# A change to a kernel

A Trainium2 kernel in Tile. Each change is traced through the code before it is run; then its result is given, and at the end why.

## The inputs

From the reference program:

~~~python
D_MODEL = 2048
BATCH = 1
SEQ = 256
DEPTH = 1
MEM_LEN = 256
XA_HEADS = 4
XA_HEAD_DIM = D_MODEL // XA_HEADS
MIX_WIDTH = D_MODEL
POOL_WIDTH = MIX_WIDTH // 2
POOL_WINDOWS = (2, 4, 8, 16)
POOL_GROUP = POOL_WIDTH // len(POOL_WINDOWS)
DN_HEAD_DIM = 128
DN_WIDTH = MIX_WIDTH - POOL_WIDTH
DN_HEADS = DN_WIDTH // DN_HEAD_DIM
DN_CONV = 4
DN_CHUNK = 64
IN_WIDTH = POOL_WIDTH + 4 * DN_WIDTH + 2 * DN_HEADS
D_FF = 256 * ((8 * D_MODEL // 3 + 255) // 256)
FFN_CONV = 3
EPS = 1e-6
kernel_name = "hybrid_pool_deltanet_memxattn_convglu"
_drawn_inputs = setup_inputs
def setup_inputs(seed: int = 0) -> dict:
    key = jax.random.key(seed)
    ks = jax.random.split(key, 32)
    f32 = jnp.float32
    def nrm(i, shape, scale):
        return jax.random.normal(ks[i], shape, f32) * scale
    def gain(i, shape):
        return 1.0 + 0.02 * jax.random.normal(ks[i], shape, f32)
    dt = jnp.exp(jax.random.uniform(ks[7], (DEPTH, DN_HEADS), f32) * (math.log(0.1) - math.log(0.001)) + math.log(0.001))
    return {
        "x": nrm(0, (BATCH, SEQ, D_MODEL), 1.0),
        "mem": nrm(1, (BATCH, MEM_LEN, D_MODEL), 1.0),
        "mix_norm_g": gain(2, (DEPTH, D_MODEL)),
        "w_in": nrm(3, (DEPTH, D_MODEL, IN_WIDTH), D_MODEL ** -0.5),
        "w_pool": nrm(4, (DEPTH, len(POOL_WINDOWS), POOL_GROUP, POOL_GROUP), POOL_GROUP ** -0.5),
        "pool_scale": gain(5, (DEPTH, POOL_WIDTH)),
        "dn_conv_w": nrm(6, (DEPTH, DN_CONV, 3 * DN_WIDTH), DN_CONV ** -0.5),
        "dn_a_log": jnp.log(jax.random.uniform(ks[8], (DEPTH, DN_HEADS), f32, 1.0, 16.0)),
        "dn_dt_bias": dt + jnp.log(-jnp.expm1(-dt)),
        "dn_norm_g": gain(9, (DEPTH, DN_HEAD_DIM)),
        "w_mix_out": nrm(10, (DEPTH, MIX_WIDTH, D_MODEL), MIX_WIDTH ** -0.5),
        "xa_norm_g": gain(11, (DEPTH, D_MODEL)),
        "mem_norm_g": gain(12, (D_MODEL,)),
        "w_xq": nrm(13, (DEPTH, D_MODEL, D_MODEL), D_MODEL ** -0.5),
        "w_xkv": nrm(14, (DEPTH, D_MODEL, 2 * D_MODEL), D_MODEL ** -0.5),
        "w_xo": nrm(15, (DEPTH, D_MODEL, D_MODEL), D_MODEL ** -0.5),
        "ffn_norm_g": gain(16, (DEPTH, D_MODEL)),
        "w_gate": nrm(17, (DEPTH, D_MODEL, D_FF), D_MODEL ** -0.5),
        "w_up": nrm(18, (DEPTH, D_MODEL, D_FF), D_MODEL ** -0.5),
        "ffn_conv_w": nrm(19, (DEPTH, FFN_CONV, D_FF), FFN_CONV ** -0.5),
        "ffn_conv_b": nrm(20, (DEPTH, D_FF), 0.01),
        "w_down": nrm(21, (DEPTH, D_FF, D_MODEL), D_FF ** -0.5),
        "final_norm_g": gain(22, (D_MODEL,)),
    }
def setup_inputs(seed=0):
    import zlib
    import numpy as np
    out = dict(_drawn_inputs(seed))
    spreads = {}
    factors = {'mix_norm_g': 3.383,
     'pool_scale': 5.008,
     'dn_norm_g': 6.902,
     'xa_norm_g': 8.0,
     'mem_norm_g': 8.0,
     'ffn_norm_g': 14.463,
     'ffn_conv_b': 39.477,
     'final_norm_g': 7.99}
    for name, (base, spread) in spreads.items():
        noise = np.random.default_rng([zlib.crc32(name.encode()), seed]).standard_normal(out[name].shape)
        drawn = base * np.exp(spread * noise) if base else spread * noise
        out[name] = __import__('jax').numpy.asarray(drawn.astype(out[name].dtype))
    for name, factor in factors.items():
        out[name] = (out[name] * factor).astype(out[name].dtype)
    return out
~~~

## The kernel

This version passes the check below. Parts that the changes do not touch are left out, as marked.

~~~python
from contextlib import ExitStack
import numpy as np
import concourse.bacc as bacc
import concourse.bass as bass
import concourse.tile as tile
from concourse import mybir
from concourse.bass_utils import run_bass_kernel_spmd
F32 = mybir.dt.float32
F32R = mybir.dt.float32r
AF = mybir.ActivationFunctionType
ALU = mybir.AluOpType
AX = mybir.AxisListType
P = 128
D = 2048
T = 256
M = 256
KT = D // P
HEADS = 8
NFF = 44
EPS = 1e-6
PRM = {}
_n = 0
# ... lines 23 to 26 left out
NPRM = _n
CST = {}
# ... lines 29 to 32 left out
NCST = _n
def hybrid_trunk(ctx, tc, a, out):
    nc = tc.nc
    act, dve, pool, pe = nc.scalar, nc.vector, nc.gpsimd, nc.tensor
    per = ctx.enter_context(tc.tile_pool(name="per", bufs=1))
    pre = ExitStack()
    psg = pre.enter_context(tc.tile_pool(name="psg", bufs=3, space=bass.MemoryType.PSUM))
    psd = pre.enter_context(tc.tile_pool(name="psd", bufs=4, space=bass.MemoryType.PSUM))
    pss = pre.enter_context(tc.tile_pool(name="pss", bufs=1, space=bass.MemoryType.PSUM))
    st = pre.enter_context(tc.tile_pool(name="st", bufs=1, side="right"))
    small = [pss, "s", 1]
    def big(name, shape, dt):
        return per.tile(shape, dt, name=name, tag="big", bufs=3)
    def ev(name, n=T):
        return per.tile([P, n], F32, name=name, tag="ev", bufs=4)
    lanes = {}
    def job(lane, gen):
        lanes.setdefault(lane, []).append(gen)
    def advance(lane):
        while lanes.get(lane):
            try:
                next(lanes[lane][0])
                return
            except StopIteration:
                lanes[lane].pop(0)
    def pump(anchor):
        for lane in list(lanes):
            if lanes[lane]:
                with tc.issue_after(anchor.ins):
                    advance(lane)
    def drain(lane):
        while lanes.get(lane):
            advance(lane)
    prm = per.tile([P, NPRM], F32, name="prm")
    cst = per.tile([P, NCST], F32, name="cst")
    def pv(k, i=None, j=None):
        s, e = PRM[k]
        if i is None:
            return prm[:, s:e]
        return prm[:, s + i:s + (i + 1 if j is None else j)]
    def cv(k):
        s, e = CST[k]
        return cst[:, s:e]
    def split(hi, lo, src):
        act.copy(hi, src)
        return dve.tensor_tensor(lo, src, hi.bitcast(F32), ALU.subtract)
    def split_scaled(hi, lo, src, g):
        act.activation(hi, src, AF.Copy, scale=g)
        dve.scalar_tensor_tensor(lo, src, g, hi.bitcast(F32), ALU.mult, ALU.subtract)
    def load_raw(src, shape, name):
        r = st.tile(shape, F32, name=name, tag="raw", bufs=3)
        nc.sync.dma_start(r, src)
        return r
    last_split = [None]
    def wsplit(raw, n, name):
        shape = [P, n, raw.shape[2]]
        out_ = []
        for g in range(0, raw.shape[1], n):
            m = min(n, raw.shape[1] - g)
            hi = st.tile(shape, F32R, name=name + "h", tag="whi", bufs=4)
            lo = st.tile(shape, F32R, name=name + "l", tag="wlo", bufs=4)
            last_split[0] = split(hi[:, :m], lo[:, :m], raw[:, g:g + m])
            out_.append((hi, lo))
        return out_
    def unit(src, name, raw=None):
        if raw is None:
            raw = load_raw(src, [P, src.shape[1], P], name)
        gr = wsplit(raw, 8, name)
        return lambda k: (gr[k // 8][0][:, k % 8, :], gr[k // 8][1][:, k % 8, :])
    def gemm_part(ps, u, src, k0, n, tot):
        i = None
        for k in range(n):
            kk = k0 + k
            h, l = u(k)
            xt = src(kk)
            full = xt.rearrange("p s t -> p (s t)")
            if kk == tot - 1:
                pe.matmul(ps[:, T:], l, xt[:, 0, :], start=False, stop=False)
                i = pe.matmul(ps, h, full, start=False, stop=True)
            else:
                pe.matmul(ps, h, full, start=kk == 0, stop=False)
                i = pe.matmul(ps[:, T:], l, xt[:, 0, :], start=False, stop=False)
            if kk % 16 in (4, 9, 15):
                pump(i)
    def gemm(units, src, nks, name):
        ps = psg.tile([P, 512], F32, name=name, tag="g")
        k0 = 0
        for u, nk in zip(units, nks):
            gemm_part(ps, u, src, k0, nk, sum(nks))
            k0 += nk
        return ps
    def evac(ps, name):
        c = ev(name + "c")
        act.copy(c, ps[:, T:])
        o = ev(name + "m")
        dve.tensor_tensor(o, ps[:, :T], c, ALU.add)
        return o
    def colsum(ps, sqs):
        for t in range(2):
            for n, sq in enumerate(sqs):
                pe.matmul(ps[:, t:t + 1], sq[:, t * P:(t + 1) * P], cv("ones")[:, :1],
                          start=n == 0, stop=n == len(sqs) - 1)
    def rfinish(sums, r, rb, name):
        ms = per.tile([P, 2], F32, name=name + "ms")
# ... lines 137 to 144 left out
        pb = small[0].tile([P, 512], F32, name=name + "pb", tag=small[1], bufs=small[2])
        pe.matmul(pb[:, :T], cv("ones"), dg, start=True, stop=True)
        act.copy(rb, pb[:, :T])
    def rtiles(name, bcast=True):
        r = per.tile([P, 2], F32, name=name + "r")
        return r, per.tile([P, T], F32, name=name + "rb", tag="rb", bufs=2) if bcast else None
    def rnorm(sqs, name, bcast=True):
        r, rb = rtiles(name, bcast)
        def run():
            yield
            ps = small[0].tile([P, 512], F32, name=name + "ps", tag=small[1], bufs=small[2])
            colsum(ps, sqs)
            yield from rfinish(ps[:, :2], r, rb, name)
        return r, rb, run()
    with tc.tile_pool(name="dn", bufs=1, reuse_waits="tile") as dn:
        nc.sync.dma_start(prm, a["prm"])
        hT = big("hT", [P, KT, 2, T], F32R)
        xraw = [st.tile([P, 8, T], F32, name="xraw", tag="raw", bufs=3) for _ in range(2)]
        w0 = st.tile([P, KT, P], F32, name="w0", tag="raw", bufs=3)
        ba = dn.tile([P, KT, 16], F32, name="ba", tag="sq", bufs=1)
        def ld(dst, src, lo, hi):
            nc.sync.dma_start(dst[:, lo:hi], src[:, lo:hi])
# ... lines 167 to 175 left out
        xss = dn.tile([P, 4, T], F32, name="xss", tag="u4", bufs=2)
        bah = dn.tile([P, KT, 16], F32R, name="bah", tag="C", bufs=2)
        bal = dn.tile([P, KT, 16], F32R, name="bal", tag="C", bufs=2)
        hsrc = lambda k: hT[:, k]
        bps = psg.tile([P, 512], F32, name="bps", tag="g")
        ps0 = psg.tile([P, 512], F32, name="in_k", tag="g")
        u0 = [None, None]
        def first(ps, kt, h, l):
            full = hT[:, kt].rearrange("p s t -> p (s t)")
            if kt == KT - 1:
                pe.matmul(ps[:, T:], l, hT[:, kt, 0, :], start=False, stop=False)
                pe.matmul(ps, h, full, start=False, stop=True)
            else:
                pe.matmul(ps, h, full, start=kt == 0, stop=False)
                pe.matmul(ps[:, T:], l, hT[:, kt, 0, :], start=False, stop=False)
        for c in range(4):
# ... lines 192 to 197 left out
            if c == 0:
                pool.tensor_tensor(xss, xc, xc, ALU.mult)
            else:
                pool.tensor_tensor(xsq[:, c * 4:c * 4 + 4], xc, xc, ALU.mult)
                pool.tensor_tensor(xss, xss, xsq[:, c * 4:c * 4 + 4], ALU.add)
            if c % 2 == 1:
                g = c // 2
                hi = st.tile([P, 8, P], F32R, name="w0h", tag="whi", bufs=4)
                lo = st.tile([P, 8, P], F32R, name="w0l", tag="wlo", bufs=4)
# ... lines 207 to 211 left out
        xsum = ev("xsum")
        nc.sync.dma_start(cst, a["cst"])
        rx, rxb, rxrun = rnorm([xsum], "rx")
        sm = lambda name: dn.tile([P, HEADS, 2], F32, name=name)
        beta, sbA, rsA, sbeA, negA = (sm(n) for n in ("beta", "sbA", "rsA", "sbeA", "negA"))
        fl = lambda t: t.rearrange("p h t -> p (h t)")
        eg = dn.tile([P, 2, HEADS, 2], F32, name="eg")
        egc, egs = eg[:, 0], eg[:, 1]
        Dm = [dn.tile([P, 4, P], F32, name=f"Dm{p}") for p in range(4)]
        last_exp = [None]
        def decays():
            bc = dn.tile([16, T], F32, name="bc", tag="xp", bufs=3)
# ... lines 224 to 226 left out
            lps = pss.tile([P, 512], F32, name="lps", tag="s")
            for t in range(2):
                pe.transpose(lps[:, t * 16:(t + 1) * 16], bc[:, t * P:(t + 1) * P], cv("ident")[0:16, 0:16])
            lg = dn.tile([P, 2, 16], F32, name="lg")
# ... lines 231 to 238 left out
            alog = lg[:, :, 8:16].rearrange("p t h -> p h t")
            act.activation(beta, blog, AF.Exp, scale=-1.0)
            dve.tensor_scalar(beta, beta, 1.0, None, ALU.add)
            dve.reciprocal(beta, beta)
            ea = dn.tile([P, 8], F32, name="ea")
# ... lines 244 to 262 left out
            mgr = dn.tile([P, P], F32R, name="mgr", tag="ktok", bufs=1)
# ... lines 264 to 266 left out
            gps = pss.tile([P, 512], F32, name="gps", tag="s")
# ... lines 268 to 271 left out
            for q in range(4):
                gm = dn.tile([P, 4, P], F32, name="gm", tag="sq", bufs=1)
                for i in range(4):
                    dve.tensor_scalar(gm[:, i, :], cv("mle"), ggf[:, q * 4 + i:q * 4 + i + 1], None, ALU.mult)
                gh, gl = (dn.tile([P, 4, P], F32R, name=n, tag="C", bufs=2) for n in ("gh", "gl"))
# ... lines 277 to 279 left out
                dps = psd.tile([P, 512], F32, name="dps", tag="d")
                pe.matmul(dps, mgr, gh.rearrange("p i c -> p (i c)"), start=True, stop=False)
                pe.matmul(dps, mgr, gl.rearrange("p i c -> p (i c)"), start=False, stop=True)
                last_exp[0] = act.activation(Dm[q], dps.rearrange("p (i c) -> p i c", i=4), AF.Exp)
                pool.tensor_tensor(Dm[q], Dm[q], cv("mle").unsqueeze(1).to_broadcast([P, 4, P]), ALU.mult)
        job("dn", decays())
        lvl = cv("lvl").rearrange("p (l c) -> p l c", l=2)
        Yall = dn.tile([P, 16, P], F32, name="Yall")
        Y = [Yall[:, 4 * p:4 * p + 4] for p in range(4)]
        pool.memset(Yall, 0.0)
        kall = dn.tile([P, HEADS, T], F32, name="kall")
        pt = lambda name: psd.tile([P, 4, P], F32, name=name, tag="d")
        st4 = lambda name, tag=None, bufs=1: dn.tile([P, 4, P], F32, name=name, tag=tag or name, bufs=bufs)
        sm4 = lambda name: dn.tile([P, 4], F32, name=name, tag=name, bufs=2)
        junk = lambda: dn.tile([P, P], F32, name="junk", tag="vse", bufs=1)
        def conv_feature(ps, comp, h, dst, name):
            m = evac(ps, name)
            xp = dn.tile([P, T + 3], F32, name=name + "xp", tag="xp", bufs=3)
            pool.memset(xp[:, 0:3], 0.0)
            pool.tensor_tensor(xp[:, 3:], m, rxb, ALU.mult)
            base = (comp * HEADS + h) * 4
            act.activation(dst, xp[:, 0:T], AF.Copy, scale=pv("dn_conv", base))
            for k in range(1, 4):
                dve.scalar_tensor_tensor(dst, xp[:, k:k + T], pv("dn_conv", base + k), dst, ALU.mult, ALU.add)
        U = []
        def key_pair(p):
            if p % 2 == 0:
                U.append(dn.tile([P, 8, P], F32, name="U", tag="u4", bufs=2))
# ... lines 308 to 322 left out
            for j in range(4):
                act.activation(junk(), ktp[:, j], AF.Square, accum_out=kn[:, j:j + 1])
            c = slice(4 * p, 4 * p + 4)
            dve.tensor_scalar(kn, kn, EPS, None, ALU.add)
            sb = fl(sbA)[:, c]
            dve.reciprocal(sb, kn)
            dve.tensor_tensor(sb, sb, fl(beta)[:, c], ALU.mult)
            for j in range(4):
                dve.scalar_tensor_tensor(u4[:, j], raw[:, j], sb[:, j:j + 1], Dm[p][:, j], ALU.mult, ALU.mult)
            pool.tensor_tensor(fl(rsA)[:, c], kn, cv("half")[:, 8:12], ALU.pow)
            dve.tensor_tensor(fl(sbeA)[:, c], sb, fl(egs)[:, c], ALU.mult)
            yield
        scr = ctx.enter_context(tc.tile_pool(name="scr", bufs=1, space=bass.MemoryType.DRAM))
        inv_done = [False] * 4
        def inverses():
            us = scr.tile([P, 16, P], F32, name="us")
            for g in range(2):
                nc.sync.dma_start(us[:, g * 8:(g + 1) * 8, :], U[g])
            W = dn.tile([P, 16, 16], F32, name="W", tag="vse", bufs=1)
            for b in range(8):
                sl = slice(16 * b, 16 * b + 16)
                nc.sync.dma_start(W[sl], us[sl, :, sl].rearrange("r m c -> m r c"))
            V = dn.tile([P, 16, 16], F32, name="V", tag="ktok", bufs=1)
            pool.memset(V, 0.0)
            pool.memset(V.rearrange("p r c -> p (r c)")[:, ::17], 1.0)
            for j in range(15):
                n, w = j + 1, 15 - j
                tmp = dn.tile([P, n, w], F32, name="tmp", tag="Zc", bufs=1)
# ... lines 351 to 353 left out
            vs_ = scr.tile([P, 16, 16], F32, name="vscr")
            nc.sync.dma_start(vs_, V)
            for b in range(8):
                sl = slice(16 * b, 16 * b + 16)
                nc.sync.dma_start(Yall[sl, :, sl], vs_[sl].rearrange("m r c -> r m c"))
            for _ in range(20):
                yield
            for p in range(4):
                u4 = U[p // 2][:, (p % 2) * 4:(p % 2) * 4 + 4]
                for l in range(2):
                    C = st4("C", "C", 2)
                    pool.tensor_tensor(C, u4, lvl[:, l].unsqueeze(1).to_broadcast([P, 4, P]), ALU.mult)
                    Z = st4("Z", "sq")
                    dve.transpose(Z.rearrange("p j c -> p (j c)"), Y[p].rearrange("p j c -> p (j c)"))
# ... lines 368 to 385 left out
                Zc = dn.tile([P, 4, 64], F32, name="Zc", tag="Zc", bufs=1)
                act.copy(Zc[0:64], zp[0:64, :, 0:64])
                yield
                qp = psd.tile([P, 4, 64], F32, name="qp6", tag="d")
# ... lines 390 to 393 left out
                pp_ = psd.tile([P, 4, 64], F32, name="pp6", tag="d")
                for j in range(4):
                    pe.matmul(pp_[0:64, j], Zc[64:128, j], Y[p][64:128, j, 64:128], start=True, stop=True)
                act.activation(Y[p][0:64, :, 64:128], pp_[0:64], AF.Copy, scale=-1.0)
                inv_done[p] = True
        def delta_pair(p, q2, v2, z2):
            hs = (2 * p, 2 * p + 1)
            c = slice(4 * p, 4 * p + 4)
            sb, rs, sbe, neg, ec = (fl(t)[:, c] for t in (sbA, rsA, sbeA, negA, egc))
            kp = kall[:, 2 * p:2 * p + 2, :]
            def more(n):
                if p == 3:
                    for _ in range(n):
                        yield
# ... lines 408 to 418 left out
            dve.tensor_scalar(qn, qn, float(P), float(P) * EPS, ALU.mult, ALU.add)
            pool.tensor_tensor(sq_, qn, cv("half")[:, :4], ALU.pow)
            raw = pt("raw_kq")
            for j in range(4):
# ... lines 423 to 429 left out
            R = st4("R")
            for j in range(4):
                act.activation(R[:, j], vps[:, j], AF.Copy, scale=rs[:, j:j + 1])
            kps = psd.tile([P, 512], F32, name="kps", tag="d")
            for i in range(2):
                pe.transpose(kps[:, i * P:(i + 1) * P], kp[:, i, 0:P], cv("ident"))
            kt_ = dn.tile([P, 2, P], F32, name="ktok", tag="ktok", bufs=1)
# ... lines 437 to 442 left out
            wps = psd.tile([P, 2, P], F32, name="wps", tag="d")
# ... lines 444 to 446 left out
            vse = dn.tile([P, 2, P], F32, name="vse", tag="vse", bufs=1)
            for i in range(2):
                act.activation(vse[:, i], wps[:, i], AF.Copy, scale=sbe[:, 2 * i:2 * i + 1])
            for i in range(2):
                dve.tensor_scalar(vs[:, 2 * i], wps[:, i], sb[:, 2 * i:2 * i + 1], None, ALU.mult)
            yield
            yield
            sps = psd.tile([P, 2, P], F32, name="sps", tag="d")
            for i in range(2):
                pe.matmul(sps[:, i], kt_[:, i], vse[:, i], start=True, stop=True)
            S = dn.tile([P, 2, P], F32, name="S", tag="vse", bufs=1)
# ... lines 458 to 460 left out
            cps = psd.tile([P, 2, 2, P], F32, name="cps", tag="d")
            for i in range(2):
                for s_, t_ in enumerate((kp, q2)):
                    pe.matmul(cps[:, s_, i], t_[:, i, P:], S[:, i], start=True, stop=True)
            qse = dn.tile([P, 2, P], F32, name="qse", tag="ktok", bufs=1)
            for i in range(2):
                j = 2 * i + 1
                dve.scalar_tensor_tensor(R[:, j], cps[:, 0, i], neg[:, j:j + 1], R[:, j], ALU.mult, ALU.add)
                act.activation(qse[:, i], cps[:, 1, i], AF.Copy, scale=ec[:, j:j + 1])
            yield
            yield
            yield from more(2)
            w1 = psd.tile([P, 2, P], F32, name="w1", tag="d")
# ... lines 474 to 493 left out
            dve.tensor_scalar(f1, f1, 1.0 / P, EPS, ALU.mult, ALU.add)
            pool.tensor_tensor(f2, f1, cv("half")[:, :4], ALU.pow)
            dve.tensor_tensor(f2, f2, sq_, ALU.mult)
            for j in range(4):
# ... lines 498 to 509 left out
        def pool_out(n, mx, wp):
            for _ in range(6 + n):
                yield
            for o_ in range(2):
                wu = lambda k: (wp[:, 0, k, o_ * P:(o_ + 1) * P], wp[:, 1, k, o_ * P:(o_ + 1) * P])
                ps = psd.tile([P, 512], F32, name="pool", tag="d")
                gemm_part(ps, wu, lambda k: mx[k], 0, 2, 2)
                f = n * 2 + o_
                c = ev("pc")
                act.activation(c, ps[:, T:], AF.Copy, scale=pv("pool_scale", f))
                yt = ev("py")
                dve.scalar_tensor_tensor(yt, ps[:, :T], pv("pool_scale", f), c, ALU.mult, ALU.add)
                split(yT[:, f, 0, :], yT[:, f, 1, :], yt)
        def pool_group(n):
            wpr = load_raw(a["w_pool"][n], [P, 2, 256], "wp")
            wp = dn.tile([P, 2, 2, 256], F32R, name="wp", tag="u4", bufs=2)
            split(wp[:, 0], wp[:, 1], wpr)
            mx = [dn.tile([P, 2, T], F32R, name="mx", tag="C", bufs=2) for _ in range(2)]
            for c in range(2):
                f = n * 2 + c
                ps = gemm([unit(a["w_in"][f], "wi")], hsrc, [KT], "in_u")
                m = evac(ps, "u")
                A = dn.tile([P, T + 16], F32, name="pA", tag="xp", bufs=3)
                pool.memset(A[:, 0:16], 0.0)
                pool.tensor_tensor(A[:, 16:], m, rxb, ALU.mult)
                src = A
                for l in range(n + 1):
                    s = 1 << l
                    lo = 2 * s - 1
                    B = dn.tile([P, T + 16], F32, name="pB", tag="xp", bufs=3)
                    pool.tensor_tensor(B[:, lo:], src[:, lo:], src[:, lo - s:T + 16 - s], ALU.add)
                    src = B
                w = 2 << n
                mt = ev("mt")
                dve.scalar_tensor_tensor(mt, src[:, 16:], 1.0 / w, A[:, 16:], ALU.mult, ALU.subtract)
                m16 = dn.tile([P, 16], F32, name="m16", tag="m16", bufs=1)
                dve.tensor_tensor(m16, src[:, 16:32], cv("inv")[:, n * 16:(n + 1) * 16], ALU.mult)
                dve.tensor_tensor(mt[:, 0:16], m16, A[:, 16:32], ALU.subtract)
                split(mx[c][:, 0, :], mx[c][:, 1, :], mt)
            job("pool", pool_out(n, mx, wp))
        rm, rmb = rtiles("rm")
        mbox = []
        def memory():
            mT = big("mT", [P, KT, 2, T], F32R)
            mbox.append(mT)
            msum = dn.tile([P, 2], F32, name="msum")
            for c in range(2):
# ... lines 557 to 559 left out
                for k in range(8):
                    kt = c * 8 + k
                    split_scaled(mT[:, kt, 0, :], mT[:, kt, 1, :], raw[:, k, :], pv("mem_g", kt))
                    if k % 2 == 1:
                        act.activation(raw[:, k - 1:k + 1], raw[:, k - 1:k + 1], AF.Square)
                        yield
                        for j in ((1,) if k == 1 else (k - 1, k)):
                            pool.tensor_tensor(raw[:, 0], raw[:, 0], raw[:, j], ALU.add)
                        yield
                yield
                ps = pss.tile([P, 512], F32, name="mps", tag="s")
                colsum(ps, [raw[:, 0, :]])
                if c == 0:
                    dve.tensor_copy(msum, ps[:, :2])
                else:
                    dve.tensor_tensor(msum, ps[:, :2], msum, ALU.add)
            yield from rfinish(msum, rm, rmb, "rm")
        for h in range(HEADS):
            ps = ps0 if h == 0 else gemm([unit(a["w_in"][16 + h], "wi")], hsrc, [KT], "in_k")
            if h > 1:
                conv_feature(ps, 1, h, kall[:, h, :], "ck")
# ... lines 581 to 587 left out
        for p in range(4):
            q2, v2, z2 = (dn.tile([P, 2, T], F32, name=n, tag=n, bufs=b) for n, b in (("q2", 2), ("v2", 1), ("z2", 2)))
            for nm, fb, comp, dst in (("q", 8, 0, q2), ("v", 24, 2, v2)):
                for i in range(2):
                    h = 2 * p + i
                    ps = gemm([unit(a["w_in"][fb + h], "wi")], hsrc, [KT], "in_" + nm)
                    conv_feature(ps, comp, h, dst[:, i, :], "c" + nm)
            for i in range(2):
                ps = gemm([unit(a["w_in"][32 + 2 * p + i], "wi")], hsrc, [KT], "in_z")
                m = evac(ps, "z")
                pool.tensor_tensor(z2[:, i, :], m, rxb, ALU.mult)
            if yT is None:
                yT = big("yT", [P, KT, 2, T], F32R)
            job("dp", delta_pair(p, q2, v2, z2))
            if p == 1:
# ... lines 603 to 606 left out
        KV = big("KV", [P, 2, 16, T], F32)
        Kt = KV[:, 0]
        Vt = KV[:, 1].rearrange("p a b -> p (a b)").rearrange("p (m d) -> p m d", m=2)
        for f in range(16):
            ps = gemm([unit(a["w_k"][f], "wk")], lambda k: mT[:, k], [KT], "kk")
            if f == 0:
                drain("mem")
            m = evac(ps, "k")
            pool.tensor_tensor(Kt[:, f, :], m, rmb, ALU.mult)
        for n in range(4):
            pvs = [psd.tile([P, 512], F32, name="pvs", tag="d") for _ in range(2)]
            for kg in range(4):
                raw = load_raw(a["w_v"][n, kg], [P, 4, 512], "wv")
                gr = wsplit(raw, 2, "wv")
                for k in range(4):
                    kt = kg * 4 + k
                    h, l = gr[k // 2][0][:, k % 2, :], gr[k // 2][1][:, k % 2, :]
                    for m_ in range(2):
                        s = slice(m_ * P, (m_ + 1) * P)
                        pe.matmul(pvs[m_], mT[:, kt, 0, s], h, start=kt == 0, stop=False)
                        pe.matmul(pvs[m_], mT[:, kt, 0, s], l, start=False, stop=False)
                        i = pe.matmul(pvs[m_], mT[:, kt, 1, s], h, start=False, stop=kt == KT - 1)
                    if kt % 2 == 1:
                        pump(i)
            for m_ in range(2):
                act.activation(Vt[:, m_, n * 512:(n + 1) * 512], pvs[m_], AF.Copy, scale=rm[:, m_:m_ + 1])
        drain("dn")
        drain("dp")
        drain("pool")
    xp_ = ctx.enter_context(tc.tile_pool(name="xres", bufs=1, reuse_waits="tile"))
    xres = xp_.tile([P, KT, T], F32, name="xres")
    for c in range(2):
        nc.sync.dma_start(xres[:, c * 8:(c + 1) * 8, :], a["xT"][c])
    def residual(ps, f, sqa, name):
        dve.tensor_tensor(xres[:, f, :], ps[:, :T], xres[:, f, :], ALU.add)
        dve.tensor_tensor(xres[:, f, :], ps[:, T:], xres[:, f, :], ALU.add)
        if f == 0:
            act.activation(sqa, xres[:, f, :], AF.Square)
            return
        s = ev(name + "s")
        act.activation(s, xres[:, f, :], AF.Square)
        pool.tensor_tensor(sqa, sqa, s, ALU.add)
    def ssum(name, n=1):
        return [xp_.tile([P, T], F32, name=f"{name}{i}", tag=f"ssum{i}", bufs=1) for i in range(n)]
    sq2 = ssum("sq2")
    h2T = big("h2T", [P, KT, 2, T], F32R)
    for f in range(16):
        ps = gemm([unit(a["w_mix"][f], "wm")], lambda k: yT[:, k], [KT], "mix")
        residual(ps, f, sq2[0], "mix")
        split_scaled(h2T[:, f, 0, :], h2T[:, f, 1, :], xres[:, f, :], pv("xa_g", f))
    r2, _, r2run = rnorm(sq2, "r2", False)
    job("r", r2run)
    hc = [None]
    hps = []
    def stationary(f):
        j = f // 4
        if f == 0:
            hps.append(big("hP", [P, 2, KT, T], F32R))
            hps.append(big("hS", [P, 2, 4, 4, 2 * P], F32R))
        hP, hS = hps
        if f % 4 == 0:
            hc[0] = hq.tile([P, 4, T], F32, name="hc", tag="hc", bufs=2)
        h = hc[0]
        act.activation(h[:, f % 4, :], xres[:, f, :], AF.Copy, scale=pv("ffn_g", f))
        if f % 4 != 3:
            return
        split(hP[:, 0, 4 * j:4 * j + 4], hP[:, 1, 4 * j:4 * j + 4], h)
        a11, a12, a21, a22 = (h[:, k:k + 2, t * P:(t + 1) * P] for t in range(2) for k in (0, 2))
        ss = hq.tile([P, 4, 2, P], F32, name="ss", tag="ss", bufs=1)
        s5, s6, s7, s3 = (ss[:, w] for w in range(4))
        pool.tensor_tensor(s5, a21, a22, ALU.subtract)
        dve.tensor_tensor(s7, a11, a21, ALU.subtract)
        pool.tensor_tensor(s6, a11, s5, ALU.subtract)
        dve.tensor_tensor(s3, a12, s6, ALU.subtract)
        fl4 = ss.rearrange("p w k t -> p w (k t)")
        split(hS[:, 0, j], hS[:, 1, j], fl4)
    oT = big("oT", [P, KT, 2, T], F32R)
    with tc.tile_pool(name="xa", bufs=1, reuse_waits="tile") as xa:
        sc = xa.tile([P, 2], F32, name="sc")
        nsc = xa.tile([P, 2], F32, name="nsc")
        def attend(h, qh, ql):
            kf = Kt[:, h * 4:h * 4 + 4, :]
            kh, kl = (xa.tile([P, 4, M], F32R, name=n, tag=n, bufs=1) for n in ("kh", "kl"))
            split(kh, kl, kf)
            yield
            sps = psd.tile([P, 2, M], F32, name="scps", tag="d")
            for t in range(2):
                s = slice(t * P, (t + 1) * P)
                for d in range(4):
                    pe.matmul(sps[:, t], qh[:, d, s], kh[:, d, :], start=d == 0, stop=False)
                    pe.matmul(sps[:, t], qh[:, d, s], kl[:, d, :], start=False, stop=False)
                    pe.matmul(sps[:, t], ql[:, d, s], kh[:, d, :], start=False, stop=d == 3)
            mxs = xa.tile([P, 2], F32, name="mxs", tag="mxs", bufs=2)
            dve.tensor_reduce(mxs, sps, AX.X, ALU.max)
            nb = xa.tile([P, 2], F32, name="nb", tag="nb", bufs=2)
            dve.tensor_tensor(nb, mxs, nsc, ALU.mult)
            e = xa.tile([P, 2, M], F32, name="e", tag="e", bufs=1)
            sums = xa.tile([P, 2], F32, name="sums", tag="sums", bufs=2)
            for t in range(2):
                act.activation(e[:, t], sps[:, t], AF.Exp, bias=nb[:, t:t + 1], scale=sc[:, t:t + 1],
                               accum_out=sums[:, t:t + 1])
            rsum = xa.tile([P, 2], F32, name="rsum", tag="rsum", bufs=2)
# ... lines 709 to 711 left out
            vh, vl = (xa.tile([P, 2, 512], F32R, name=n, tag=n, bufs=1) for n in ("vh", "vl"))
# ... lines 713 to 715 left out
            tps = psd.tile([P, 2, T], F32, name="tps", tag="d")
# ... lines 717 to 719 left out
            ph, pl = (xa.tile([P, 2, T], F32R, name=n, tag=n, bufs=1) for n in ("ph", "pl"))
            split(ph, pl, tps)
            yield
            for d2 in range(2):
                ops = psd.tile([P, 2, T], F32, name="ops2", tag="d")
                for d in range(2):
                    c = slice((d2 * 2 + d) * P, (d2 * 2 + d + 1) * P)
                    for m_ in range(2):
                        pe.matmul(ops[:, d], vh[:, m_, c], ph[:, m_, :], start=m_ == 0, stop=False)
# ... lines 729 to 733 left out
        for h in range(4):
            qh, ql = (xa.tile([P, 4, T], F32R, name=n, tag=n, bufs=2) for n in ("qh", "ql"))
            for d in range(4):
                ps = gemm([unit(a["w_xq"][h * 4 + d], "wq")], lambda k: h2T[:, k], [KT], "xq")
                m = evac(ps, "q")
                split(qh[:, d, :], ql[:, d, :], m)
                if h == 0 and d == 0:
                    drain("r")
                    dve.tensor_scalar(sc, r2, 512 ** -0.5, None, ALU.mult)
# ... lines 743 to 747 left out
        for f in range(3):
            u = unit(a["w_xo"][f], "wo")
            ps = psg.tile([P, 512], F32, name="xo", tag="g")
            head.append((u, ps))
            gemm_part(ps, u, osrc, 0, 12, KT)
        drain("xa")
        for f in range(3):
            u, ps = head[f]
            gemm_part(ps, lambda k: u(k + 12), osrc, 12, 4, KT)
            residual(ps, f, sq3[0], "xo")
    hq = pre.enter_context(tc.tile_pool(name="hq", bufs=1, reuse_waits="tile"))
    for f in range(3):
        stationary(f)
    for f in range(3, 16):
        ps = gemm([unit(a["w_xo"][f], "wo")], osrc, [KT], "xo")
        residual(ps, f, sq3[0], "xo")
        stationary(f)
    r3, _, r3run = rnorm(sq3, "r3", False)
    job("r", r3run)
    NB = NFF // 4
    hP, hS = hps
    pre.close()
    pm = ctx.enter_context(tc.tile_pool(name="pm", bufs=1, space=bass.MemoryType.PSUM, reuse_waits="tile"))
    small[:] = [pm, "t", 2]
    fp = ctx.enter_context(tc.tile_pool(name="ff", bufs=1, reuse_waits="tile"))
    ring = big("ring", [P, 8, 1024], F32)
    xspill = scr.tile([2, P, D], F32, name="xspill")
    aspill = scr.tile([NB, P, 4, T], F32, name="aspill")
    bank = lambda name: pm.tile([P, 512], F32, name=name, tag="m", bufs=6)
    turn = lambda name: pm.tile([P, 2, T], F32, name=name, tag="t", bufs=2)
    half = lambda t: slice(t * P, (t + 1) * P)
    def plain(t, k):
        return lambda j, i: (hP[:, 0, 4 * j + k + i, half(t)], hP[:, 1, 4 * j + k + i, half(t)])
    def mixed(w):
        return lambda j, i: (hS[:, 0, j, w, half(i)], hS[:, 1, j, w, half(i)])
    A11, A12, A21, A22 = (plain(t, k) for t in range(2) for k in (0, 2))
    S5, S6, S7, S3 = (mixed(w) for w in range(4))
    def product(ps, stat, j, w, first=False, last=False):
        for i in range(2):
            xh, xl = stat(j, i)
            wh, wl = w[0][:, i], w[1][:, i]
            pe.matmul(ps, xh, wh, start=first and i == 0, stop=False, skip_group_check=True)
            pe.matmul(ps, xh, wl, start=False, stop=False, skip_group_check=True)
            m = pe.matmul(ps, xl, wh, start=False, stop=last and i == 1, skip_group_check=True)
        pump(m)
    head_b = NB - 3
    acts = {}
    def rows_of_x():
        for q in range(8):
            t, n = q % 2, q // 2
            yield
            tp = pm.tile([P, 512], F32, name="xtp", tag="t", bufs=2)
            for i in range(4):
                pe.transpose(tp[:, half(i)], xres[:, 4 * n + i, half(t)], cv("ident"))
            xt = fp.tile([P, 512], F32, name="xt", tag="sg", bufs=2)
            act.copy(xt, tp)
            nc.sync.dma_start(xspill[t, :, n * 512:(n + 1) * 512], xt)
            yield
    def convolve(b, cg, cu):
        if b == head_b:
            ac = acts[b] = fp.tile([P, 4, 2, T], F32R, name="ac", tag="ac", bufs=1)
        else:
            af = acts[b] = fp.tile([P, 4, T], F32, name="af", tag="af", bufs=2)
        for p in range(2):
            yield
            gt, ut = turn("gt"), turn("ut")
            for ps, src in ((gt, cg), (ut, cu)):
                for i in range(2):
                    for t in range(2):
                        pe.transpose(ps[:, i, half(t)], src[t][:, half(2 * p + i)], cv("ident"))
            yield
            sg = fp.tile([P, 2, T], F32, name="sg", tag="sg", bufs=2)
            for i in range(2):
                f = 4 * b + 2 * p + i
                act.activation(sg[:, i], gt[:, i], AF.Identity, bias=pv("ffn_cb", f), scale=pv("ffn_cw", 3 * f + 2))
                for s in (1, 2):
                    dve.scalar_tensor_tensor(sg[:, i, s:], gt[:, i, :T - s], pv("ffn_cw", 3 * f + 2 - s), sg[:, i, s:],
                                             ALU.mult, ALU.add)
                yield
            act.activation(sg, sg, AF.Silu)
            yield
            s = slice(2 * p, 2 * p + 2)
            if b == head_b:
                dve.tensor_tensor(sg, ut, sg, ALU.mult)
                yield
                split(ac[:, s, 0], ac[:, s, 1], sg)
            else:
                dve.tensor_tensor(af[:, s], ut, sg, ALU.mult)
            yield
        if b < head_b:
            nc.sync.dma_start(aspill[b], af)
    raw = lambda b, j, w: fp.tile([P, 2, 512], F32, name="wr", tag="wr", bufs=6)
    def load(b, j, w):
        r = raw(b, j, w)
        nc.sync.dma_start(r, a["w_gu"][b, j, :, w])
        return r
    def parts(src):
        h = fp.tile([P, 2, 512], F32R, name="wh", tag="wh", bufs=5)
        l = fp.tile([P, 2, 512], F32R, name="wl", tag="wl", bufs=5)
        act.copy(h, src)
        dve.tensor_tensor(l, src, h.bitcast(F32), ALU.subtract)
        return h, l
    slot = [0]
    def sumtile():
        slot[0] += 1
        return ring[:, slot[0] % 8].rearrange("p (i c) -> p i c", i=2)
    def results():
        return [fp.tile([P, 512], F32, name=n, tag=n, bufs=1) for n in ("c11", "c12", "c21", "c22", "q1", "u2")]
    job("xr", rows_of_x())
    c11, c12, c21, c22, q1, u2 = results()
    JS, JP = (0,), (1, 2, 3)
    for b in range(NB):
        b1, b3, b5, b6, b7 = (bank(n) for n in ("b1", "b3", "b5", "b6", "b7"))
        t2s, b21s = {}, {}
        for j in JS:
            f_, l_ = j == JS[0], j == JS[-1]
            b11, b22, b12 = load(b, j, 0), load(b, j, 2), load(b, j, 1)
            product(b1, A11, j, parts(b11), first=f_)
            product(b3, S3, j, parts(b22), first=f_)
            t1, t2, t3 = sumtile(), sumtile(), sumtile()
            dve.tensor_tensor(t1, b11, b12, ALU.add)
            product(b5, S5, j, parts(t1), first=f_, last=l_)
            dve.tensor_tensor(t2, t1, b22, ALU.add)
            product(b6, S6, j, parts(t2), first=f_, last=l_)
            dve.tensor_tensor(t3, b12, b22, ALU.add)
            product(b7, S7, j, parts(t3), first=f_)
            t2s[j] = t2
            b21s[j] = load(b, j, 3)
        if b == 0:
# ... lines 877 to 884 left out
        for j in JP:
# ... lines 886 to 897 left out
            product(b7, A22, j, w)
        act.activation(c22, c22, AF.Copy, scale=r3[:, 1:2])
        act.activation(q1, q1, AF.Copy, scale=r3[:, 0:1])
        act.activation(u2, u2, AF.Copy, scale=r3[:, 1:2])
        dve.scalar_tensor_tensor(c12, b3, r3[:, 0:1], q1, ALU.mult, ALU.add)
        dve.scalar_tensor_tensor(c22, b2, r3[:, 1:2], c22, ALU.mult, ALU.add)
        for j in JS:
# ... lines 905 to 907 left out
            product(b7, A22, j, parts(t2s[j]), last=l_)
        act.activation(c11, b1, AF.Copy, scale=r3[:, 0:1])
        dve.scalar_tensor_tensor(c21, b7, r3[:, 1:2], u2, ALU.mult, ALU.subtract)
        job("cv", convolve(b, (c11, c21), (c12, c22)))
    drain("xr")
    arow = big("arow", [P, head_b, 4, T], F32)
    for b in range(head_b):
        nc.sync.dma_start(arow[:, b], aspill[b])
        acts[b] = arow[:, b]
    aring = big("aring", [P, 4, 4, 2, T], F32R)
    fin = big("fin", [P, 3, D], F32)
    for t in range(2):
        nc.sync.dma_start(fin[:, t], xspill[t])
    nc.sync.dma_start(fin[:, 2], a["fin_row"])
    acc = {}
    def accs(n):
        for t in range(2):
            acc[t, n] = bank("acc") if n < 3 else pm.tile([P, 512], F32, name="acc", tag="t", bufs=2)
    accs(0)
    accs(1)
    blocks = [head_b, head_b + 1, *range(head_b), NB - 1]
    order = [b * 4 + i for b in blocks for i in range(4)]
    def both(n):
        b = blocks[n]
        s = aring[:, n % 4]
        split(s[:, :, 0], s[:, :, 1], acts[b])
        acts[b] = s
    def down(k, t, n, w, first, last):
        ah, al = (acts[k // 4][:, k % 4, s, half(t)] for s in range(2))
        wh, wl = (x[:, n % 2] for x in w)
        pe.matmul(acc[t, n], ah, wh, start=first, stop=False)
        pe.matmul(acc[t, n], ah, wl, start=False, stop=False)
        return pe.matmul(acc[t, n], al, wh, start=False, stop=last)
    def rows(k, c):
        rw = fp.tile([P, 2, 512], F32, name="wd", tag="wr", bufs=6)
        nc.sync.dma_start(rw, a["w_down"][k, :, c])
        return parts(rw)
    both(1)
    steps = [(k, c) for c in range(2) for k in order[:4]] + [(k, c) for k in order[4:-2] for c in range(2)]
    for m, (k, c) in enumerate(steps):
        if m == 4:
            drain("cv")
            accs(2)
            accs(3)
        n = blocks.index(k // 4)
        if k % 4 == 2 and c == 0 and 0 < n < NB - 1:
            both(n + 1)
        w = rows(k, c)
        for t in range(2):
            for n in (2 * c, 2 * c + 1):
                i = down(k, t, n, w, k == order[0], False)
            pump(i)
    late = [(k, [rows(k, c) for c in range(2)]) for k in order[-2:]]
    fs = xp_.tile([P, 16], F32, name="fs")
    ssq, msf, rf = fs[:, 0:8].rearrange("p (t n) -> p t n", t=2), fs[:, 8:10], fs[:, 10:12]
    for t in range(2):
        for n in range(4):
            for k, w in late:
                down(k, t, n, w[n // 2], False, k == order[-1])
            c = slice(n * 512, (n + 1) * 512)
            dve.tensor_tensor(fin[:, t, c], acc[t, n], fin[:, t, c], ALU.add)
            junk = fp.tile([P, 512], F32, name="fj", tag="sg", bufs=2)
            act.activation(junk, fin[:, t, c], AF.Square, accum_out=ssq[:, t, n:n + 1])
            if n < 3:
                pool.tensor_tensor(fin[:, t, c], fin[:, t, c], fin[:, 2, c], ALU.mult)
        dve.tensor_reduce(msf[:, t:t + 1], ssq[:, t], AX.X, ALU.add)
        dve.tensor_scalar(msf[:, t:t + 1], msf[:, t:t + 1], 1.0 / D, EPS, ALU.mult, ALU.add)
        pool.tensor_tensor(rf[:, t:t + 1], msf[:, t:t + 1], cv("half")[:, :1], ALU.pow)
        c = slice(3 * 512, D)
        dve.scalar_tensor_tensor(fin[:, t, c], fin[:, t, c], rf[:, t:t + 1], fin[:, 2, c], ALU.mult, ALU.mult)
        nc.sync.dma_start(out[t, :, c], fin[:, t, c])
        c = slice(0, 512)
        act.activation(fin[:, t, c], fin[:, t, c], AF.Copy, scale=rf[:, t:t + 1])
        nc.scalar.dma_start(out[t, :, c], fin[:, t, c])
        c = slice(512, 1536)
        dve.tensor_scalar(fin[:, t, c], fin[:, t, c], rf[:, t:t + 1], None, ALU.mult)
        nc.sync.dma_start(out[t, :, c], fin[:, t, c])
def _constants():
    i = np.arange(P)
    r, c = i[:, None], i[None, :]
    blocks = np.zeros((P, NCST), np.float32)
    def put(k, v):
        s, e = CST[k]
        blocks[:, s:e] = v
    put("ident", r == c)
    put("ones", 1.0)
    put("mle", r <= c)
    put("mgt", r > c)
    lv = []
    for s in (16, 32):
        lv.append((r // (2 * s) == c // (2 * s)) & (r // s % 2 == 0) & (c // s % 2 == 1))
    put("lvl", np.concatenate(lv, 1))
    inv = np.concatenate([1.0 / np.minimum(np.arange(1, 17), w) for w in (2, 4, 8, 16)])
    put("inv", inv[None, :])
    put("half", np.array([-0.5] * 8 + [0.5] * 8)[None, :])
    return blocks
def _layout(inp):
    g = {k: np.asarray(v) for k, v in inp.items()}
    c = np.ascontiguousarray
    feat = lambda w: c(w.reshape(KT, P, -1, P).transpose(2, 1, 0, 3))
    w_in = g["w_in"][0]
    xkv = g["w_xkv"][0]
# ... lines 1010 to 1020 left out
    tok = lambda v: c(v[0].T.reshape(2, 8, P, 256).transpose(0, 2, 1, 3))
    return {
        "xT": tok(g["x"]),
        "memT": tok(g["mem"]),
        "prm": c(prm),
        "cst": _constants(),
        "ba": c(w_in[:, 5120:].reshape(KT, P, 16).transpose(1, 0, 2)),
        "w_in": feat(w_in[:, :5120]),
        "w_pool": c(g["w_pool"][0].reshape(4, 2, P, 256).transpose(0, 2, 1, 3)),
# ... lines 1030 to 1035 left out
        "w_down": c(g["w_down"][0].reshape(NFF, P, 2, 2, 512)),
        "fin_row": c(np.broadcast_to(g["final_norm_g"].reshape(1, D), (P, D))),
    }
def kernel(**inputs):
    nc = bacc.Bacc("TRN2", target_bir_lowering=False, num_devices=1, dynamic_dma_scratch_size=1024)
    arrays = _layout(inputs)
    a = {k: nc.dram_tensor(f"in_{k}", v.shape, mybir.dt.from_np(v.dtype), kind="ExternalInput").ap()
         for k, v in arrays.items()}
    out = nc.dram_tensor("out_0_dram", (2, P, D), F32, kind="ExternalOutput").ap()
    with tile.TileContext(nc) as tc:
        with ExitStack() as ctx:
            hybrid_trunk(ctx, tc, a, out)
    r = run_bass_kernel_spmd(nc, [{f"in_{k}": v for k, v in arrays.items()}], core_ids=[0])
    o = r.results[0]["out_0_dram"]
    return np.ascontiguousarray(o.reshape(1, T, D))
~~~

## The check

Each version is built for the chip and then run in the instruction-level simulator with its race detector on. The run must end, and the outputs must be finite and agree with the reference within bounds. A version can fail by a data race, a semaphore race, a deadlock, NaN or inf, wrong values, a read of memory that it has not written, or a refusal by the build. The simulator fills memory that was never written with NaN and refuses most reads of bytes that still belong to an earlier tile. Tile gives a tile its slot at its first write; tiles of one tag take their slots in the order in which the code first writes them, while other ready work may be reordered; a deadlock over slots is found when the kernel is built.

## Change 1, to the kernel above

~~~diff
--- before.py
+++ after.py
@@ -665,11 +665,14 @@
             hps.append(big("hS", [P, 2, 4, 4, 2 * P], F32R))
         hP, hS = hps
         if f % 4 == 0:
-            hc[0] = hq.tile([P, 4, T], F32, name="hc", tag="hc", bufs=2)
+            hc[0] = hq.tile([P, 4, T], F32, name="hc", tag="hc", bufs=1)
         h = hc[0]
         act.activation(h[:, f % 4, :], xres[:, f, :], AF.Copy, scale=pv("ffn_g", f))
-        if f % 4 != 3:
-            return
+        if f % 4 == 3 and f < KT - 1:
+            combine(j)
+    def combine(j):
+        hP, hS = hps
+        h = hc[0]
         split(hP[:, 0, 4 * j:4 * j + 4], hP[:, 1, 4 * j:4 * j + 4], h)
         a11, a12, a21, a22 = (h[:, k:k + 2, t * P:(t + 1) * P] for t in range(2) for k in (0, 2))
         ss = hq.tile([P, 4, 2, P], F32, name="ss", tag="ss", bufs=1)
@@ -755,7 +758,7 @@
             u, ps = head[f]
             gemm_part(ps, lambda k: u(k + 12), osrc, 12, 4, KT)
             residual(ps, f, sq3[0], "xo")
-    hq = pre.enter_context(tc.tile_pool(name="hq", bufs=1, reuse_waits="tile"))
+    hq = ctx.enter_context(tc.tile_pool(name="hq", bufs=1, reuse_waits="tile"))
     for f in range(3):
         stationary(f)
     for f in range(3, 16):
@@ -791,12 +794,13 @@
             m = pe.matmul(ps, xl, wh, start=False, stop=last and i == 1, skip_group_check=True)
         pump(m)
     head_b = NB - 3
+    acb = fp.tile([P, 4, 2, T], F32R, name="acb")
     acts = {}
     def rows_of_x():
         for q in range(8):
             t, n = q % 2, q // 2
             yield
-            tp = pm.tile([P, 512], F32, name="xtp", tag="t", bufs=2)
+            tp = (turn("xtp") if q else turn0).rearrange("p i t -> p (i t)")
             for i in range(4):
                 pe.transpose(tp[:, half(i)], xres[:, 4 * n + i, half(t)], cv("ident"))
             xt = fp.tile([P, 512], F32, name="xt", tag="sg", bufs=2)
@@ -805,9 +809,9 @@
             yield
     def convolve(b, cg, cu):
         if b == head_b:
-            ac = acts[b] = fp.tile([P, 4, 2, T], F32R, name="ac", tag="ac", bufs=1)
+            ac = acts[b] = acb
         else:
-            af = acts[b] = fp.tile([P, 4, T], F32, name="af", tag="af", bufs=2)
+            af = acts[b] = ring[:, 4 + b % 2].rearrange("p (i t) -> p i t", i=4)
         for p in range(2):
             yield
             gt, ut = turn("gt"), turn("ut")
@@ -850,9 +854,10 @@
     slot = [0]
     def sumtile():
         slot[0] += 1
-        return ring[:, slot[0] % 8].rearrange("p (i c) -> p i c", i=2)
+        return ring[:, slot[0] % 4].rearrange("p (i c) -> p i c", i=2)
     def results():
         return [fp.tile([P, 512], F32, name=n, tag=n, bufs=1) for n in ("c11", "c12", "c21", "c22", "q1", "u2")]
+    turn0 = turn("xt0")
     job("xr", rows_of_x())
     c11, c12, c21, c22, q1, u2 = results()
     JS, JP = (0,), (1, 2, 3)
@@ -864,6 +869,8 @@
             b11, b22, b12 = load(b, j, 0), load(b, j, 2), load(b, j, 1)
             product(b1, A11, j, parts(b11), first=f_)
             product(b3, S3, j, parts(b22), first=f_)
+            if b == 0:
+                combine(3)
             t1, t2, t3 = sumtile(), sumtile(), sumtile()
             dve.tensor_tensor(t1, b11, b12, ALU.add)
             product(b5, S5, j, parts(t1), first=f_, last=l_)
@@ -915,10 +922,6 @@
         nc.sync.dma_start(arow[:, b], aspill[b])
         acts[b] = arow[:, b]
     aring = big("aring", [P, 4, 4, 2, T], F32R)
-    fin = big("fin", [P, 3, D], F32)
-    for t in range(2):
-        nc.sync.dma_start(fin[:, t], xspill[t])
-    nc.sync.dma_start(fin[:, 2], a["fin_row"])
     acc = {}
     def accs(n):
         for t in range(2):
@@ -952,6 +955,11 @@
         n = blocks.index(k // 4)
         if k % 4 == 2 and c == 0 and 0 < n < NB - 1:
             both(n + 1)
+            if n == NB - 2:
+                fin = big("fin", [P, 3, D], F32)
+                for t in range(2):
+                    nc.sync.dma_start(fin[:, t], xspill[t])
+                nc.sync.dma_start(fin[:, 2], a["fin_row"])
         w = rows(k, c)
         for t in range(2):
             for n in (2 * c, 2 * c + 1):
@@ -968,20 +976,17 @@
             dve.tensor_tensor(fin[:, t, c], acc[t, n], fin[:, t, c], ALU.add)
             junk = fp.tile([P, 512], F32, name="fj", tag="sg", bufs=2)
             act.activation(junk, fin[:, t, c], AF.Square, accum_out=ssq[:, t, n:n + 1])
-            if n < 3:
-                pool.tensor_tensor(fin[:, t, c], fin[:, t, c], fin[:, 2, c], ALU.mult)
+            dve.tensor_tensor(fin[:, t, c], fin[:, t, c], fin[:, 2, c], ALU.mult)
         dve.tensor_reduce(msf[:, t:t + 1], ssq[:, t], AX.X, ALU.add)
         dve.tensor_scalar(msf[:, t:t + 1], msf[:, t:t + 1], 1.0 / D, EPS, ALU.mult, ALU.add)
         pool.tensor_tensor(rf[:, t:t + 1], msf[:, t:t + 1], cv("half")[:, :1], ALU.pow)
-        c = slice(3 * 512, D)
-        dve.scalar_tensor_tensor(fin[:, t, c], fin[:, t, c], rf[:, t:t + 1], fin[:, 2, c], ALU.mult, ALU.mult)
-        nc.sync.dma_start(out[t, :, c], fin[:, t, c])
-        c = slice(0, 512)
-        act.activation(fin[:, t, c], fin[:, t, c], AF.Copy, scale=rf[:, t:t + 1])
-        nc.scalar.dma_start(out[t, :, c], fin[:, t, c])
-        c = slice(512, 1536)
-        dve.tensor_scalar(fin[:, t, c], fin[:, t, c], rf[:, t:t + 1], None, ALU.mult)
-        nc.sync.dma_start(out[t, :, c], fin[:, t, c])
+        for h, q in enumerate((nc.scalar, nc.sync)):
+            c = slice(h * 1024, (h + 1) * 1024)
+            if h == 0:
+                act.activation(fin[:, t, c], fin[:, t, c], AF.Copy, scale=rf[:, t:t + 1])
+            else:
+                dve.tensor_scalar(fin[:, t, c], fin[:, t, c], rf[:, t:t + 1], None, ALU.mult)
+            q.dma_start(out[t, :, c], fin[:, t, c])
 def _constants():
     i = np.arange(P)
     r, c = i[:, None], i[None, :]
~~~

### Trace

1. The diff in order.
 - `hc`: bufs 2 to 1.
 - `stationary`: the second half becomes `combine(j)`, called for f = 3, 7, 11. It touches `hP`, `hS` and `ss`.
 - `hq`: opened in `ctx` instead of `pre`.
 - `acb`: a plain `fp` tile replaces tag "ac".
 - `rows_of_x`: takes `turn("xtp")` or `turn0`, PSUM tag "t".
 - `af`: becomes `ring[:, 4 + b % 2]`, and tag "af" goes.
 - `sumtile`: modulo 8 to modulo 4.
 - `turn0`: created before `job("xr", ...)`.
 - `combine(3)`: called in block 0.
 - `fin`: allocated and loaded inside the steps loop.
 - Tail: all four column pieces multiplied by `fin[:, 2]` on the vector engine, then scaled in two halves of 1024.

2. Does `hc` with one slot deadlock? f = 0..3 writes the four columns of one `hc`, and at f = 3 `combine(0)` reads it. At f = 4 a new `hc` is first written by `act.activation(h[:, 0, :], ...)`, which must wait for the readers in `combine(0)`: two split operations and the four subtractions. Those depend on `hc` and `ss` only, plus the slots of `hP` and `hS` for j = 0. All are earlier in the code, and the scalar copies of both splits are issued before f = 4. The same holds at f = 8 and f = 12. The wait costs time only.

3. After f = 15 `combine` is not called, so `hc[0]` stays the tile of f = 12..15. Who writes `hP[:, :, 12:16]` before it is read? In block 0, `JS = (0,)`: `product(b1, A11, 0, ...)` reads `hP` entries 0 and 1, and `product(b3, S3, 0, ...)` reads `hS[:, s, 0, 3]`. Both come from `combine(0)`. Next stands `if b == 0: combine(3)`, and j = 3 is read only in `for j in JP`, later in the trace. Its body is left out in part, but it stands after the writer either way. `hS` at j = 3 is written there too.

4. Names: `combine` is a function of the enclosing body, defined before the first call of `stationary`. It unpacks `hps` itself and reads `hc[0]`. `ss` comes from `hq`, which must still be open in block 0. The line `hq = ctx.enter_context(...)` keeps it open past `pre.close()`, so that move is what makes the late call legal.

5. Does closing `pre` under an open `hq` break the stack? `st` has `side="right"`; `psg`, `psd` and `pss` are PSUM; `hq` is on the default side, above `xres`. Nothing on the default side remains in `pre`. On exit `ctx` unwinds `ff`, `pm`, `hq`, `xres` in that order.

6. Space in the feed-forward stage. `hq` now stays: `hc` is 4·256·4 = 4096 bytes, `ss` is 4·2·128·4 = 4096 bytes, together 8192. Tag "af" removed 2 · 4·256·4 = 8192 bytes. `acb` is 4·2·256·4 = 8192 bytes, as "ac" was. The net is zero, and the earlier stage shrinks by 4096 bytes.

7. The ring with four sum slots. Block 0 calls `sumtile` three times: slots 1, 2, 3. Block 1: 0, 1, 2. Block 2: 3, 0, 1. Block 10: counters 31, 32, 33, so slots 3, 0, 1. Within a block the three are distinct. `t2` is held for `parts(t2s[j])` at the block's end; could a later sum replace it? The printed part of the second loop shows `product(b7, A22, j, w)`, and lines 886 to 897 are left out. Whether they call `sumtile` is not shown. If they made three calls per j, counter 10 would already have landed on `t2`'s slot 2 under modulo 8, and that version passes. The printed code shows no fourth call. The next block's writes come after the read in the code, so they are ordered as write after read.

8. `af` in slots 4 and 5: `ring[:, 4 + b % 2]` is [P, 1024], split as i = 4, t = 256. Sums use 0..3, so the two are disjoint. Block 0 writes slot 4 and `aspill[0]` reads it; block 2 writes slot 4 again after that DMA in trace order. Block 7 uses slot 5 and spills; block 9 rewrites 5; block 10 rewrites 4. Block 8 uses `acb`. Each `af` has both p halves written before its DMA or `both`.

9. `acts[9]` and `acts[10]` now live in `ring`, which is a "big" tile with three slots. Does the rotation jam? Before the tail the three slots hold `hP`, `hS` and `ring`. `arow` and `aring` are the next two first writes; `hP` and `hS` both have their last readers in block 10, so both are freed. `both(1)` reads ring slot 5 and writes `aring`; it needs no free third slot. All three tiles are 32 KiB or less.

10. When does `fin` get its slot? `blocks` is [8, 9, 0..7, 10]. At k = 30, c = 0, n = 9 = NB − 2: `both(10)` reads `acts[10]`, ring slot 4, and then `fin` is first written. `drain("cv")` at m == 4 has already traced `convolve(10)`. So every ring access precedes `fin` in the trace, and its DMA waits on work already issued. Had `fin` stayed at its old place there would have been no third slot; the diff moves it.

11. Can the sync queue block itself? The `fin` loads wait for `both(10)`, and later `rows` loads sit behind them. `both(10)` needs `convolve(10)` and `aring` slot 10 % 4 = 2, last used by n = 6, whose `down` matmuls came before n = 9 and whose weights were loaded already. No item there waits for a later load. `fin` exists under that name before the tail loop, since k = 30 is always in `steps`.

12. `turn0`: the tile call is early, but the slot comes at first write, the transposes of q = 0, the same point as before. `turn` gives [P, 2, 256] fp32, one 2 KiB bank, and the rearrange gives [P, 512]. The `r` and `cv` lanes keep their order of first writes on tag "t". It is assigned before any pump runs the generator.

13. `acb`: first written in `convolve(8)`, both p halves, and read by `down` for k = 32..35, index [:, k % 4, s, half]. Those reads come first in `steps`, after the pumps of blocks 9 and 10. `convolve(8)` has about 14 yields, and a block has at least seven products in the printed first part plus more after it; this order is as it was.

14. The tail: each piece gets `acc + x`, then Square into `ssq`, then `dve.tensor_tensor(..., fin[:, 2, c], ALU.mult)` in place; the write follows the Square read as a tracked dependency. All four pieces carry the gain, and then columns 0..1023 are scaled on the scalar engine and 1024..2047 on the vector engine, each sent once. The old piece 3 got gain and `rf` in one operation, so the product is the same up to rounding. All operands are in SBUF except `acc`, the one PSUM input of its instruction.

15. Weighing: no fault stands. The riskiest new access is the first write of `fin`, which needs a slot of tag "big" that the ring may still hold for `acts[10]`; `both(n + 1)`, the ring's last reader, stands directly before `fin = big(...)`, so that slot can come free. The next riskiest is the late `combine(3)`, closed by its place before `for j in JP`. What remains open is the unseen lines 886 to 897. The forecast is that the version passes.

Verdict before the run: it passes the check (chance of passing: 88 in 100).

### Result

The version passed the check.

## Why change 1 passed

A near version deadlocked:

~~~text
DeadlockException: Deadlock detected!
Tile aring_11681 (needed by I-11690, InstTensorCopy from kernel.py::77) is waiting for a slot of tag 'big' of pool 'per' (bufs=3); all of that tag's slots are held by arow_11672, fin_11682, ring_7666.
Tile wh_11972 (needed by I-11974, InstTensorCopy from kernel.py::851) is waiting for a slot of tag 'wh' (without tag= or offset=, a tile's tag is its name) of pool 'ff' (bufs=5); all of that tag's slots are held by wh_11880, wh_11898, wh_11916, wh_11934, wh_11954.
[cut]
~~~

From that version to this one:

~~~diff
--- before.py
+++ after.py
@@ -923,8 +923,4 @@
         acts[b] = arow[:, b]
     aring = big("aring", [P, 4, 4, 2, T], F32R)
-    fin = big("fin", [P, 3, D], F32)
-    for t in range(2):
-        nc.sync.dma_start(fin[:, t], xspill[t])
-    nc.sync.dma_start(fin[:, 2], a["fin_row"])
     acc = {}
     def accs(n):
@@ -960,4 +956,9 @@
         if k % 4 == 2 and c == 0 and 0 < n < NB - 1:
             both(n + 1)
+            if n == NB - 2:
+                fin = big("fin", [P, 3, D], F32)
+                for t in range(2):
+                    nc.sync.dma_start(fin[:, t], xspill[t])
+                nc.sync.dma_start(fin[:, 2], a["fin_row"])
         w = rows(k, c)
         for t in range(2):
~~~

The place most easily broken is tag "big" of pool `per`, with three slots. The change moves `af` into `ring[:, 4 + b % 2]`, so `ring` must live until `both(10)` reads `acts[10]`, ring slot 4. That `both(10)` writes into `aring`.

The near version creates and loads `fin` at once. In code order the first writes are then `arow`, `fin`, and only later `aring`, in `both(1)`. The message names this state: `aring` waits for a slot while `arow_11672`, `fin_11682` and `ring_7666` hold all three. `ring` cannot leave before `both(10)`, and `both(10)` needs `aring`. The waiting `wh` tile is likely a consequence.

In the passing version `fin = big(...)` stands after `both(n + 1)` under `if n == NB - 2`. With NB = 11 that is n = 9, block 7, k = 30. `aring` is already first written. The last reader of `arow` is `both(9)` and that of `ring` is `both(10)`; both are traced above `fin`, so a slot comes free for it.

The deciding rule, that slots go out at first write in code order, comes from the task's account of Tile; that a tag has `bufs` slots shows in the message. In the kernel before the change, `af` had its own tag, so `ring` was free before the tail.

On a chip. No chip run of this version is shown, and a pass in the simulator leaves that open.

The trace in hindsight. Steps 9 and 10 decided it: the slot rotation and the late `fin`.

One statement is false and others are loose. Loose is step 10: "Had `fin` stayed at its old place there would have been no third slot". The shortage was real, but `fin` did get a slot; the tile left without one was `aring`. False is step 13: "at least seven products in the printed first part". The printed loop over `JS = (0,)` makes five. The 14 yields recount correctly. Steps 11 and 15 take it that `fin` gets the slot of `ring` and so waits for `both(10)`. That is not established: `arow` has its last reader in `both(9)`, traced earlier, so `fin` can take that slot instead.

Step 7 rested on left-out lines about further `sumtile` calls, and step 3 partly on the left-out loop body. The pass settles both doubts for this simulator run. The byte sums of step 6 and the ring slots of steps 7 and 8 recount as stated.

To carry over. When a change parks data in a long-lived tile of a shared tag, list that tag's tiles by first write and find the tile's last reader. Check that no later tile takes a slot which that reader's own output still needs.
